# A change to a kernel

A Trainium2 kernel in Tile for eight cores. Each change is traced through the code before it is run; then its result is given, and at the end why.

## The inputs

From the reference program:

~~~python
D_MODEL = 1024
BATCH = 1
SEQ = 2048
DEPTH = 1
CHUNK = 64
POOL_WIDTH = D_MODEL // 2
POOL_WINDOWS = (2, 4, 8, 16)
N_POOL_GROUPS = len(POOL_WINDOWS)
POOL_GROUP = POOL_WIDTH // N_POOL_GROUPS
SB_WIDTH = D_MODEL - POOL_WIDTH
SB_HEAD_DIM = 64
SB_HEADS = SB_WIDTH // SB_HEAD_DIM
Q_BLOCK = 128
D_FF = 4 * D_MODEL
PLE_DIM = 256
IN_WIDTH = POOL_WIDTH + 3 * SB_WIDTH
EPS = 1e-6
kernel_name = "hybrid_pool_stickbreaking_block"
_drawn_inputs = setup_float32
def setup_float32(seed: int = 0) -> dict:
    key = jax.random.key(0)
    ks = jax.random.split(key, 20)
    f32 = jnp.float32
    def nrm(k, shape, fan_in):
        return jax.random.normal(k, shape, f32) * (fan_in ** -0.5)
    def gain(k, shape):
        return 1.0 + 0.05 * jax.random.normal(k, shape, f32)
    return {
        "x": jax.random.normal(ks[0], (BATCH, SEQ, D_MODEL), f32),
        "p": jax.random.normal(ks[1], (DEPTH, BATCH, SEQ, PLE_DIM), f32),
        "g_mix_pre": gain(ks[2], (DEPTH, D_MODEL)),
        "w_in": nrm(ks[3], (DEPTH, D_MODEL, IN_WIDTH), D_MODEL),
        "w_pool": nrm(ks[4], (DEPTH, N_POOL_GROUPS, POOL_GROUP, POOL_GROUP), POOL_GROUP),
        "pool_scale": gain(ks[5], (DEPTH, POOL_WIDTH)),
        "g_sb": gain(ks[6], (DEPTH, SB_WIDTH)),
        "w_out": nrm(ks[7], (DEPTH, D_MODEL, D_MODEL), D_MODEL),
        "g_mix_post": gain(ks[8], (DEPTH, D_MODEL)),
        "g_mlp_pre": gain(ks[9], (DEPTH, D_MODEL)),
        "w_up": nrm(ks[10], (DEPTH, D_MODEL, D_FF), D_MODEL),
        "w_down": nrm(ks[11], (DEPTH, D_FF, D_MODEL), D_FF),
        "g_mlp_post": gain(ks[12], (DEPTH, D_MODEL)),
        "w_ple_gate": nrm(ks[13], (DEPTH, D_MODEL, D_MODEL), D_MODEL),
        "w_ple_proj": nrm(ks[14], (DEPTH, PLE_DIM, D_MODEL), PLE_DIM),
        "g_ple": gain(ks[15], (DEPTH, D_MODEL)),
    }
def setup_float32(seed=0):
    import zlib
    import numpy as np
    out = dict(_drawn_inputs(seed))
    spreads = {}
    factors = {}
    for name, (base, spread) in spreads.items():
        noise = np.random.default_rng([zlib.crc32(name.encode()), seed]).standard_normal(out[name].shape)
        drawn = base * np.exp(spread * noise) if base else spread * noise
        out[name] = __import__('jax').numpy.asarray(drawn.astype(out[name].dtype))
    for name, factor in factors.items():
        out[name] = (out[name] * factor).astype(out[name].dtype)
    return out
def setup_inputs():
    return {k: jnp.asarray(v).astype(jnp.bfloat16) for k, v in setup_float32(0).items()}
~~~

## The kernel

This version passes the check below. Lines that stand in the diff are not repeated here, as marked.

~~~python
import numpy as np
import ml_dtypes
import concourse.bass as bass
from concourse import mybir
BF = mybir.dt.bfloat16
F32 = mybir.dt.float32
AF = mybir.ActivationFunctionType
ALU = mybir.AluOpType
GROUPS = [list(range(8))]
EPS = 1e-6
WINDOWS = (2, 4, 8, 16)
def input_shard_spec():
    return {}
def _tables():
    stat = np.zeros((128, 256), np.float32)
    stat[:, :128] = np.eye(128)
    t = np.arange(128)
    stat[:, 128:] = np.where(t[None, :] < t[:, None], 0.0, -30000.0)
    per = np.zeros((8, 128, 68), np.float32)
    for r in range(8):
        for g, w in enumerate(WINDOWS):
            cnt = np.minimum(128 * r + np.arange(16) + 1, w)
            per[r, :, g * 16:(g + 1) * 16] = (1.0 / cnt)[None, :]
        per[r, :, 64] = 1.0
        if r == 0:
            per[r, :16, 64] = 0.0
    return stat.astype(ml_dtypes.bfloat16), per
def kernel(tc, ins, outs):
    nc = tc.nc
    x, p, out = ins["x"], ins["p"], outs[0]
    stat_np, per_np = _tables()
    stat_d = nc.inline_tensor(stat_np, name="stat_tab")
    per_d = nc.inline_tensor(per_np, name="per_tab")
# ... lines 34 to 51 stand in the diff
        dmask = stat[:, 128:256]
        grow = cst.tile([24, 128], BF, name="grow")
        nc.scalar.dma_start(out=grow[0:8, :], in_=ins["g_mix_pre"][0].rearrange("(k p) -> k p", p=128))
        nc.scalar.dma_start(out=grow[8:16, :], in_=ins["g_mlp_pre"][0].rearrange("(k p) -> k p", p=128))
# ... lines 56 to 83 stand in the diff
        nc.gpsimd.memset(zero[:], 0.0)
# ... lines 85 to 143 stand in the diff
            cc.wait_inc(sem, i1 + i2, acquire=[rqk[T][:], rv[T][:]])
# ... lines 145 to 313 stand in the diff
~~~

## The check

Each version is built for the chip and then run in the instruction-level simulator with its race detector on. The run must end, and the outputs must be finite and agree with the reference within bounds. A version can fail by a data race, a semaphore race, a deadlock, NaN or inf, wrong values, a read of memory that it has not written, or a refusal by the build. The simulator fills memory that was never written with NaN and refuses most reads of bytes that still belong to an earlier tile. Tile gives a tile its slot at its first write; tiles of one tag take their slots in the order in which the code first writes them, while other ready work may be reordered; a deadlock over slots is found when the kernel is built.

## Change 1, to the kernel above

~~~diff
--- before.py
+++ after.py
@@ -34,18 +34,19 @@
     pid = nc.sync.partition_id()
     from contextlib import ExitStack
     with ExitStack() as st:
-        def pool(name, bufs=1):
-            return st.enter_context(tc.sbuf_pool(name=name, bufs=bufs))
-        cst = pool("cst")
+        cst = st.enter_context(tc.sbuf_pool(name="cst", bufs=1))
+        wk = st.enter_context(tc.sbuf_pool(name="wk", bufs=1))
+        big = st.enter_context(tc.sbuf_pool(name="big", bufs=1))
         ps = st.enter_context(tc.psum_pool(name="ps", bufs=1))
-        ring = pool("ring", 6)
-        wk = pool("wk")
+        SLOT = 8192
+        def place(slot, shape, dt, name, byte=0, bufs=1):
+            return big.tile(shape, dt, name=name, tag=name, bufs=bufs, offset=slot * SLOT + byte)
+        def psum(shape, dt, tag):
+            bufs = {"z": 2, "tr": 1, "o": 1, "acc": 1, "mm": 2}[tag]
+            return ps.tile(shape, dt, name=tag, tag=tag, bufs=bufs)
         xt = [cst.tile([128, 1024], BF, name=f"x{T}") for T in range(2)]
-        xh = wk.tile([32, 1024], BF, name="xh")
+        xh = place(4, [32, 1024], BF, "xh", 6144)
         nc.sync.dma_start(out=xt[0][:], in_=x[0, bass.ds(pid * 128, 128), :])
-        nc.sync.dma_start(out=xt[1][:], in_=x[0, bass.ds(pid * 128 + 1024, 128), :])
-        nc.sync.dma_start(out=xh[0:16, :], in_=x[0, bass.ds((pid * 128 + 2032) % 2048, 16), :])
-        nc.sync.dma_start(out=xh[16:32, :], in_=x[0, bass.ds(pid * 128 + 1008, 16), :])
         stat = cst.tile([128, 256], BF, name="stat")
         nc.scalar.dma_start(out=stat[:], in_=stat_d[:, :])
         ident = stat[:, 0:128]
@@ -56,28 +57,50 @@
         nc.scalar.dma_start(out=grow[16:20, :], in_=ins["g_sb"][0].rearrange("(k p) -> k p", p=128))
         nc.scalar.dma_start(out=grow[20:24, :], in_=ins["pool_scale"][0].rearrange("(k p) -> k p", p=128))
         w_in = ins["w_in"][0].rearrange("(k p) n -> p k n", p=128)
-        def wtile():
-            return ring.tile([128, 8, 512], BF, name="w", tag="w")
+        w_up = ins["w_up"][0].rearrange("(k p) n -> p k n", p=128)
+        w_dn = ins["w_down"][0].rearrange("(f j p) n -> f p j n", p=128, j=4)
+        w_gt = ins["w_ple_gate"][0].rearrange("(k p) n -> p k n", p=128)
         win = []
-        for lo in (512, 1024, 1536, 0):
-            w = wtile()
+        def load_win(lo, slot):
+            w = place(slot, [128, 8, 512], BF, f"win{slot}")
             nc.sync.dma_start(out=w[:], in_=w_in[:, :, lo:lo + 512])
             win.append(w)
+        load_win(512, 0)
+        nc.sync.dma_start(out=xt[1][:], in_=x[0, bass.ds(pid * 128 + 1024, 128), :])
+        load_win(1024, 1)
+        nc.sync.dma_start(out=xh[0:16, :], in_=x[0, bass.ds((pid * 128 + 2032) % 2048, 16), :])
+        nc.sync.dma_start(out=xh[16:32, :], in_=x[0, bass.ds(pid * 128 + 1008, 16), :])
         per = cst.tile([128, 68], F32, name="per")
         nc.sync.dma_start(out=per[:], in_=per_d[bass.ds(pid, 1), :, :].rearrange("o p c -> (o p) c"))
-        gbc = {}
-        for n in ("g_mix_post", "g_mlp_post", "g_ple"):
-            gbc[n] = cst.tile([128, 1024], BF, name=n)
-            nc.scalar.dma_start(out=gbc[n][:], in_=ins[n][0:1, :].partition_broadcast(128).rearrange("p o c -> p (o c)") if False else ins[n][0, :].partition_broadcast(128))
+        load_win(1536, 2)
+        load_win(0, 3)
         wpool = cst.tile([128, 4, 128], BF, name="wpool")
-        nc.scalar.dma_start(out=wpool[:], in_=ins["w_pool"][0].rearrange("g c d -> c g d"))
-        pt = [wk.tile([128, 256], BF, name=f"pt{T}") for T in range(2)]
+        nc.sync.dma_start(out=wpool[:], in_=ins["w_pool"][0].rearrange("g c d -> c g d"))
+        pt = [place(4, [128, 256], BF, f"pt{T}", 4608 + 512 * T) for T in range(2)]
         for T in range(2):
             nc.sync.dma_start(out=pt[T][:], in_=p[0, 0, bass.ds(pid * 128 + 1024 * T, 128), :])
-        wple = cst.tile([128, 2, 1024], BF, name="wple")
+        wple = place(6, [128, 2, 1024], BF, "wple")
         nc.sync.dma_start(out=wple[:], in_=ins["w_ple_proj"][0].rearrange("(k p) n -> p k n", p=128))
-        wout = cst.tile([128, 8, 1024], BF, name="wout")
+        gbc = {}
+        gbc["g_ple"] = place(6, [128, 1024], BF, "gple", 4096)
+        for n in ("g_mix_post", "g_mlp_post"):
+            gbc[n] = cst.tile([128, 1024], BF, name=n)
+        for n in ("g_ple", "g_mix_post", "g_mlp_post"):
+            nc.sync.dma_start(out=gbc[n][:], in_=ins[n][0, :].partition_broadcast(128))
+        wout = place(8, [128, 8, 1024], BF, "wout")
         nc.sync.dma_start(out=wout[:], in_=ins["w_out"][0].rearrange("(k p) n -> p k n", p=128))
+        def load_up(fc, slot, nm="u"):
+            w = place(slot, [128, 8, 512], BF, f"{nm}{fc}")
+            nc.sync.dma_start(out=w[:], in_=w_up[:, :, fc * 512:(fc + 1) * 512])
+            return w
+        def load_dn(fc, slot, nm="d"):
+            w = place(slot, [128, 4, 1024], BF, f"{nm}{fc}")
+            nc.sync.dma_start(out=w[:], in_=w_dn[fc])
+            return w
+        def load_gt(n, slot):
+            w = place(slot, [128, 8, 512], BF, f"gt{n}")
+            nc.sync.dma_start(out=w[:], in_=w_gt[:, :, n * 512:(n + 1) * 512])
+            return w
         mh = cst.tile([128, 8], F32, name="mh")
         nc.gpsimd.memset(mh[:], -0.5)
         zero = cst.tile([128, 1], F32, name="zero")
@@ -85,59 +108,54 @@
         rqk = [cst.tile([128, 8, 2, 128], BF, name=f"rqk{T}") for T in range(2)]
         rv = [cst.tile([128, 8, 64], BF, name=f"rv{T}") for T in range(2)]
         ro = [cst.tile([128, 8, 64], BF, name=f"ro{T}") for T in range(2)]
-        gat = [[cst.tile([128, 8, 512], BF, name=f"gat{T}{n}") for n in range(2)] for T in range(1)]
-        gat.append(gat[0])
         for T in range(2):
             nc.gpsimd.memset(rqk[T][64:128, :, :, :], 0.0)
-        def rms(src, n, scale, width=1):
-            P = src.shape[0]
-            junk = wk.tile([128, 1024], BF, name="junk", tag="junk", bufs=2)
-            ms = wk.tile([128, 1], F32, name="ms", tag="ms", bufs=4)
-            nc.scalar.activation(junk[0:P, 0:n], src, AF.Square, scale=scale, accum_out=ms[0:P, :])
-            rs = wk.tile([128, 1], F32, name="rs", tag="rs", bufs=4)
-            nc.gpsimd.tensor_scalar(out=rs[0:P, :], in0=ms[0:P, :], scalar1=EPS, scalar2=None, op0=ALU.add)
-            nc.gpsimd.tensor_tensor(out=rs[0:P, :], in0=rs[0:P, :], in1=mh[0:P, 0:1], op=ALU.pow)
-            return rs[0:P, :]
-        def psum(shape, dt, tag):
-            bufs = {"z": 2, "tr": 1, "o": 1, "acc": 1, "mm": 2}[tag]
-            return ps.tile(shape, dt, name=tag, tag=tag, bufs=bufs)
-        gp = psum([128, 24], BF, "tr")
-        nc.tensor.transpose(gp[:], grow[:], ident[0:24, 0:24])
+        def rsq(ms, w=1, scale2=None):
+            rs = wk.tile([128, 8], F32, name="rs", tag="rs", bufs=6)[0:ms.shape[0], 0:w]
+            nc.gpsimd.tensor_scalar(out=rs, in0=ms, scalar1=EPS, scalar2=None, op0=ALU.add)
+            nc.gpsimd.tensor_tensor(out=rs, in0=rs, in1=mh[0:ms.shape[0], 0:w], op=ALU.pow)
+            return rs
+        def square(src, n, scale, ms):
+            junk = wk.tile([128, 1024], BF, name="junk", tag="junk", bufs=1)
+            nc.scalar.activation(junk[0:src.shape[0], 0:n], src, AF.Square, scale=scale, accum_out=ms)
+        def msq():
+            return wk.tile([128, 2], F32, name="ms", tag="ms", bufs=6)
+        hnT = place(4, [128, 8, 288], BF, "hnT")
+        mqk = [place(5, [64, 8, 2, 128], BF, f"mqk{T}", 4096 * T) for T in range(2)]
+        mv = [place(6, [128, 8, 64], BF, f"mv{T}", 6144 + 1024 * T) for T in range(2)]
         gT = cst.tile([128, 24], F32, name="gT")
-        nc.vector.tensor_copy(gT[:], gp[:])
-        hnT = wk.tile([128, 8, 288], BF, name="hnT")
-        def norm_T(src, P, dst, gcol, mask=None):
-            rs = rms(src, 1024, 1.0 / 32)
+        def norm(src, P, mask=None):
+            ms = msq()
+            square(src, 1024, 1.0 / 32, ms[0:P, 0:1])
+            rs = rsq(ms[0:P, 0:1])
             if mask is not None:
                 nc.vector.tensor_mul(rs, rs, mask)
             hn = wk.tile([128, 1024], BF, name="hn", tag="hn", bufs=2)
             nc.vector.tensor_scalar(out=hn[0:P, :], in0=src, scalar1=rs, scalar2=None, op0=ALU.mult)
+            return hn
+        def norm_T(hn, P, dst):
             tp = psum([128, 8, 128], BF, "tr")
             for k in range(8):
                 nc.tensor.transpose(tp[:, k, 0:P], hn[0:P, k * 128:(k + 1) * 128], ident[0:P, 0:P])
-            if isinstance(dst, list):
-                for (lo, n, d) in dst:
-                    nc.vector.tensor_tensor(out=d, in0=tp[:, :, lo:lo + n], in1=gT[:, gcol:gcol + 8].unsqueeze(2).to_broadcast([128, 8, n]), op=ALU.mult)
-            else:
-                nc.vector.tensor_tensor(out=dst, in0=tp[:, :, 0:P], in1=gT[:, gcol:gcol + 8].unsqueeze(2).to_broadcast([128, 8, P]), op=ALU.mult)
+            for (lo, n, d) in dst:
+                nc.vector.tensor_tensor(out=d, in0=tp[:, :, lo:lo + n], in1=gT[:, 0:8].unsqueeze(2).to_broadcast([128, 8, n]), op=ALU.mult)
         colA = (16, 160)
-        mqk = [wk.tile([64, 8, 2, 128], BF, name=f"mqk{T}") for T in range(2)]
-        mv = [wk.tile([128, 8, 64], BF, name=f"mv{T}") for T in range(2)]
-        def qkv(T):
+        def qk(T, c):
             c0 = colA[T]
-            for c in range(2):
-                q4 = psum([128, 4, 128], F32, "mm")
-                for h in range(4):
-                    for k in range(8):
-                        nc.tensor.matmul(q4[:, h, :], lhsT=win[c][:, k, h * 128:(h + 1) * 128], rhs=hnT[:, k, c0:c0 + 128], start=(k == 0), stop=(k == 7))
-                mv_ = mqk[T][:, :, c, :].rearrange("p (j g) t -> p g j t", g=2)
-                nc.vector.tensor_copy(mv_[:, 0], q4[0:64])
-                nc.scalar.copy(mv_[:, 1], q4[64:128])
+            q4 = psum([128, 4, 128], F32, "mm")
+            for h in range(4):
+                for k in range(8):
+                    nc.tensor.matmul(q4[:, h, :], lhsT=win[c][:, k, h * 128:(h + 1) * 128], rhs=hnT[:, k, c0:c0 + 128], start=(k == 0), stop=(k == 7))
+            mv_ = mqk[T][:, :, c, :].rearrange("p (j g) t -> p g j t", g=2)
+            nc.vector.tensor_copy(mv_[:, 0], q4[0:64])
+            nc.scalar.copy(mv_[:, 1], q4[64:128])
+        def vproj(T):
+            c0 = colA[T]
             v = psum([128, 512], F32, "mm")
             for k in range(8):
                 nc.tensor.matmul(v[:], lhsT=hnT[:, k, c0:c0 + 128], rhs=win[2][:, k, :], start=(k == 0), stop=(k == 7))
             nc.vector.tensor_copy(mv[T][:], v[:].rearrange("p (h c) -> p h c", h=8))
-        om = [wk.tile([128, 8, 64], BF, name=f"om{T}") for T in range(2)]
+        om = [cst.tile([128, 8, 64], BF, name=f"om{T}") for T in range(2)]
         def send_qkv(cc, T, sem):
             i1 = cc.remote_dma_broadcast_einops(rqk[T][0:64].rearrange("p s c t -> p s (c t)"), mqk[T][:].rearrange("p s c t -> p s (c t)"), remote_sem=sem, rearrange="R p S f -> S p R f")
             i2 = cc.remote_dma_broadcast_einops(rv[T][:], mv[T][:], remote_sem=sem, rearrange="R p S f -> S p R f")
@@ -145,169 +163,329 @@
         def send_o(cc, T, sem):
             i2 = cc.remote_dma_broadcast_einops(ro[T][:], om[T][:], remote_sem=sem, rearrange="R p S f -> S p R f")
             cc.wait_inc(sem, i2, acquire=[ro[T][:]])
-        def send_out(cc, T, n, om_, sem):
-            i2 = cc.remote_dma_broadcast_einops(gat[T][n][:], om_[:], remote_sem=sem, repeat="R p f -> S p R f")
-            cc.wait_inc(sem, i2, acquire=[gat[T][n][:]])
-        def attend(T, r):
-            nkeys = 1024 * T + 128 * (r + 1)
-            R = wk.tile([128, 2049], F32, name="R", tag="R", bufs=2)
-            nc.gpsimd.memset(R[:, nkeys:nkeys + 1], 1.0)
-            pieces = [(T, r + 1)] + ([(0, 8)] if T else [])
-            o = psum([128, 64], F32, "o")
-            first = True
-            for pi, (Tk, nb) in enumerate(pieces):
-                base = 1024 * Tk
-                diag = pi == 0
-                for c0 in reversed(range(0, nb, 4)):
-                    c1 = min(c0 + 4, nb)
+        class Piece:
+            pass
+        def attention(after):
+            pieces = []
+            for T in range(2):
+                for r in range(8):
+                    blk = Piece()
+                    blk.R = blk.o = None
+                    lst = [(T, r + 1)] + ([(0, 8)] if T else [])
+                    for pi, (Tk, nb) in enumerate(lst):
+                        q = Piece()
+                        q.blk, q.T, q.r, q.Tk, q.nb = blk, T, r, Tk, nb
+                        q.first, q.last = pi == 0, pi == len(lst) - 1
+                        pieces.append(q)
+            osm = [wk.tile([128, 8, 64], F32, name=f"os{T}", tag="os", bufs=1) for T in range(1)] * 2
+            mso = [cst.tile([128, 8], F32, name=f"mso{T}") for T in range(2)]
+            def Z(q):
+                blk = q.blk
+                nkeys = 1024 * q.T + 128 * (q.r + 1)
+                if q.first:
+                    blk.R = wk.tile([128, 2049], F32, name="R", tag="R", bufs=2)
+                    nc.gpsimd.memset(blk.R[:, nkeys:nkeys + 1], 1.0)
+                R, base, n = blk.R, 1024 * q.Tk, q.nb * 128
+                for c0 in reversed(range(0, q.nb, 4)):
+                    c1 = min(c0 + 4, q.nb)
                     z = psum([128, 512], F32, "z")
-                    n = (c1 - c0) * 128
-                    has = diag and c1 == nb
-                    nc.tensor.matmul(z[:, 0:n], lhsT=rqk[T][:, r, 0, :], rhs=rqk[Tk][:, c0:c1, 1, :], start=True, stop=not has)
+                    w = (c1 - c0) * 128
+                    has = q.first and c1 == q.nb
+                    nc.tensor.matmul(z[:, 0:w], lhsT=rqk[q.T][:, q.r, 0, :], rhs=rqk[q.Tk][:, c0:c1, 1, :], start=True, stop=not has)
                     if has:
-                        nc.tensor.matmul(z[:, n - 128:n], lhsT=ident, rhs=dmask, start=False, stop=True)
-                    nc.scalar.activation(R[:, base + c0 * 128:base + c0 * 128 + n], z[:, 0:n], AF.Sigmoid, scale=-0.125)
-                n = nb * 128
+                        nc.tensor.matmul(z[:, w - 128:w], lhsT=ident, rhs=dmask, start=False, stop=True)
+                    nc.scalar.activation(R[:, base + c0 * 128:base + c0 * 128 + w], z[:, 0:w], AF.Sigmoid, scale=-0.125)
                 rv_ = R[:, base:base + n][:, ::-1]
-                nc.vector.tensor_tensor_scan(out=rv_, data0=rv_, data1=zero[:].to_broadcast([128, n]), initial=R[:, base + n:base + n + 1] if not diag else 1.0, op0=ALU.mult, op1=ALU.add)
-                a = wk.tile([128, 1024], BF, name="a", tag="a", bufs=2)
-                nc.gpsimd.tensor_tensor(out=a[:, 0:n], in0=R[:, base + 1:base + n + 1], in1=R[:, base:base + n], op=ALU.subtract)
+                nc.vector.tensor_tensor_scan(out=rv_, data0=rv_, data1=zero[:].to_broadcast([128, n]), initial=1.0 if q.first else R[:, base + n:base + n + 1], op0=ALU.mult, op1=ALU.add)
+                q.a = wk.tile([128, 1024], BF, name="a", tag="a", bufs=2)
+                nc.gpsimd.tensor_tensor(out=q.a[:, 0:n], in0=R[:, base + 1:base + n + 1], in1=R[:, base:base + n], op=ALU.subtract)
+            def TR(q):
                 tp = psum([128, 8, 128], BF, "tr")
-                for j in range(nb):
-                    nc.tensor.transpose(tp[:, j, :], a[:, j * 128:(j + 1) * 128], ident)
-                aT = wk.tile([128, 8, 128], BF, name="aT", tag="aT", bufs=2)
-                nc.scalar.copy(aT[:, 0:nb, :], tp[:, 0:nb, :])
-                for j in range(nb):
-                    last = pi == len(pieces) - 1 and j == nb - 1
-                    nc.tensor.matmul(o[:], lhsT=aT[:, j, :], rhs=rv[Tk][:, j, :], start=first, stop=last)
-                    first = False
-            os_ = wk.tile([128, 64], F32, name="os", tag="os", bufs=2)
-            nc.vector.tensor_copy(os_[:], o[:])
-            rs = rms(os_[:], 64, 0.125)
-            nc.vector.tensor_scalar(out=om[T][:, r, :], in0=os_[:], scalar1=rs, scalar2=None, op0=ALU.mult)
+                for j in range(q.nb):
+                    nc.tensor.transpose(tp[:, j, :], q.a[:, j * 128:(j + 1) * 128], ident)
+                q.aT = wk.tile([128, 8, 128], BF, name="aT", tag="aT", bufs=2)
+                nc.scalar.copy(q.aT[:, 0:q.nb, :], tp[:, 0:q.nb, :])
+            def AV(q):
+                blk, T, r = q.blk, q.T, q.r
+                if q.first:
+                    blk.o = psum([128, 64], F32, "o")
+                for j in range(q.nb):
+                    nc.tensor.matmul(blk.o[:], lhsT=q.aT[:, j, :], rhs=rv[q.Tk][:, j, :], start=q.first and j == 0, stop=q.last and j == q.nb - 1)
+                if q.last:
+                    os_ = osm[T]
+                    nc.vector.tensor_copy(os_[:, r, :], blk.o[:])
+                    square(os_[:, r, :], 64, 0.125, mso[T][:, r:r + 1])
+                    ends = {3: 0, 7: 4} if T == 0 else {3: 0, 6: 4, 7: 7}
+                    if r in ends:
+                        lo = ends[r]
+                        rs = rsq(mso[T][:, lo:r + 1], r + 1 - lo)
+                        nc.vector.tensor_tensor(out=om[T][:, lo:r + 1, :], in0=os_[:, lo:r + 1, :], in1=rs.unsqueeze(2).to_broadcast([128, r + 1 - lo, 64]), op=ALU.mult)
+                    if r == 7:
+                        after(T)
+            steps, nA = [], None
+            N = len(pieces)
+            steps.append((pieces[0].nb * 128, lambda: Z(pieces[0])))
+            steps.append((pieces[1].nb * 128, lambda: Z(pieces[1])))
+            for i in range(N + 1):
+                if i + 2 < N:
+                    steps.append((pieces[i + 2].nb * 128, lambda i=i: Z(pieces[i + 2])))
+                if i < N:
+                    steps.append((pieces[i].nb * 128, lambda i=i: TR(pieces[i])))
+                if i >= 1:
+                    steps.append((pieces[i - 1].nb * 64, lambda i=i: AV(pieces[i - 1])))
+                    if pieces[i - 1].T == 0 and pieces[i - 1].r == 7:
+                        nA = len(steps)
+            return steps, nA
         ypT = cst.tile([128, 4, 256], BF, name="ypT")
-        def pool_mix():
-            uT = wk.tile([128, 4, 288], F32, name="uT")
-            for g in range(4):
-                u = psum([128, 288], F32, "mm")
-                for k in range(8):
-                    nc.tensor.matmul(u[:], lhsT=win[3][:, k, g * 128:(g + 1) * 128], rhs=hnT[:, k, :], start=(k == 0), stop=(k == 7))
-                nc.scalar.copy(uT[:, g, :], u[:])
-            for g in range(4):
-                w = WINDOWS[g]
-                cur = uT[:, g, :].rearrange("p (b t) -> p b t", b=2)
-                s = 1
-                while s < w:
-                    nxt = wk.tile([128, 2, 144], F32, name="win", tag="win", bufs=2)
-                    lo = 2 * s - 1
-                    nc.gpsimd.tensor_tensor(out=nxt[:, :, lo:144], in0=cur[:, :, lo:144], in1=cur[:, :, lo - s:144 - s], op=ALU.add)
-                    cur = nxt
-                    s *= 2
-                d = wk.tile([128, 2, 128], BF, name="d", tag="d", bufs=2)
-                uv = uT[:, g, :].rearrange("p (b t) -> p b t", b=2)
-                nc.vector.scalar_tensor_tensor(out=d[:], in0=cur[:, :, 16:144], scalar=1.0 / w, in1=uv[:, :, 16:144], op0=ALU.mult, op1=ALU.subtract)
-                f = wk.tile([128, 16], F32, name="f16", tag="f16", bufs=2)
-                nc.vector.tensor_mul(f[:], cur[:, 0, 16:32], per[:, g * 16:(g + 1) * 16])
-                nc.vector.tensor_sub(d[:, 0, 0:16], f[:], uv[:, 0, 16:32])
-                y = psum([128, 256], F32, "mm")
-                nc.tensor.matmul(y[:], lhsT=wpool[:, g, :], rhs=d[:].rearrange("p b t -> p (b t)"), start=True, stop=True)
-                nc.vector.tensor_scalar(out=ypT[:, g, :], in0=y[:], scalar1=gT[:, 20 + g:21 + g], scalar2=None, op0=ALU.mult)
+        uT = place(7, [128, 4, 288], F32, "uT")
+        def u_proj(g):
+            u = psum([128, 288], F32, "mm")
+            for k in range(8):
+                nc.tensor.matmul(u[:], lhsT=win[3][:, k, g * 128:(g + 1) * 128], rhs=hnT[:, k, :], start=(k == 0), stop=(k == 7))
+            nc.scalar.copy(uT[:, g, :], u[:])
+        dd = {}
+        def pool_win(g):
+            w = WINDOWS[g]
+            cur = uT[:, g, :].rearrange("p (b t) -> p b t", b=2)
+            s = 1
+            while s < w:
+                nxt = place(7, [128, 2, 144], F32, "win", 4608, bufs=2)
+                lo = 2 * s - 1
+                nc.gpsimd.tensor_tensor(out=nxt[:, :, lo:144], in0=cur[:, :, lo:144], in1=cur[:, :, lo - s:144 - s], op=ALU.add)
+                cur = nxt
+                s *= 2
+            d = place(7, [128, 2, 128], BF, "dpool", 6912, bufs=2)
+            uv = uT[:, g, :].rearrange("p (b t) -> p b t", b=2)
+            nc.vector.scalar_tensor_tensor(out=d[:], in0=cur[:, :, 16:144], scalar=1.0 / w, in1=uv[:, :, 16:144], op0=ALU.mult, op1=ALU.subtract)
+            f = wk.tile([128, 16], F32, name="f16", tag="f16", bufs=2)
+            nc.vector.tensor_mul(f[:], cur[:, 0, 16:32], per[:, g * 16:(g + 1) * 16])
+            nc.vector.tensor_sub(d[:, 0, 0:16], f[:], uv[:, 0, 16:32])
+            dd[g] = d
+        def pool_mm(g):
+            y = psum([128, 256], F32, "mm")
+            nc.tensor.matmul(y[:], lhsT=wpool[:, g, :], rhs=dd[g][:].rearrange("p b t -> p (b t)"), start=True, stop=True)
+            nc.vector.tensor_scalar(out=ypT[:, g, :], in0=y[:], scalar1=gT[:, 20 + g:21 + g], scalar2=None, op0=ALU.mult)
         e = [cst.tile([128, 1024], BF, name=f"e{T}") for T in range(2)]
-        def ple(T):
+        pTs = {}
+        def ple_T(T):
             tp = psum([128, 2, 128], BF, "tr")
             for k in range(2):
                 nc.tensor.transpose(tp[:, k, :], pt[T][:, k * 128:(k + 1) * 128], ident)
-            pT = wk.tile([128, 2, 128], BF, name="pT", tag="pT")
+            pT = wk.tile([128, 2, 128], BF, name="pT", tag="pT", bufs=2)
             nc.vector.tensor_copy(pT[:], tp[:])
+            pTs[T] = pT
+        def ple_mm(T):
             pe = psum([128, 1024], F32, "acc")
+            ms = msq()
             for n in range(2):
                 for k in range(2):
-                    nc.tensor.matmul(pe[:, n * 512:(n + 1) * 512], lhsT=pT[:, k, :], rhs=wple[:, k, n * 512:(n + 1) * 512], start=(k == 0), stop=(k == 1))
-            rs = rms(pe[:], 1024, 1.0 / 32)
+                    nc.tensor.matmul(pe[:, n * 512:(n + 1) * 512], lhsT=pTs[T][:, k, :], rhs=wple[:, k, n * 512:(n + 1) * 512], start=(k == 0), stop=(k == 1))
+            square(pe[:], 1024, 1.0 / 32, ms[:, 0:1])
+            rs = rsq(ms[:, 0:1])
             nc.vector.scalar_tensor_tensor(out=e[T][:], in0=pe[:], scalar=rs, in1=gbc["g_ple"][:], op0=ALU.mult, op1=ALU.mult)
-        w_up = ins["w_up"][0].rearrange("(k p) n -> p k n", p=128)
-        w_dn = ins["w_down"][0].rearrange("(f j p) n -> f p j n", p=128, j=4)
-        w_gt = ins["w_ple_gate"][0].rearrange("(k p) n -> p k n", p=128)
         ht = [cst.tile([128, 1024], F32, name=f"h{T}") for T in range(2)]
-        def resid(T, acc, g, base):
-            rs = rms(acc[:], 1024, 1.0 / 32)
-            tmp = wk.tile([128, 1024], F32, name="tmp", tag="tmp")
-            nc.vector.scalar_tensor_tensor(out=tmp[:], in0=acc[:], scalar=rs, in1=gbc[g][:], op0=ALU.mult, op1=ALU.mult)
-            nc.vector.tensor_add(ht[T][:], tmp[:], base)
-        def mix(T):
-            tp = psum([128, 4, 128], BF, "tr")
-            rof = ro[T][:].rearrange("p h c -> p (h c)")
-            for k in range(4):
-                nc.tensor.transpose(tp[:, k, :], rof[:, k * 128:(k + 1) * 128], ident)
-            ysT = wk.tile([128, 4, 128], BF, name="ysT", tag="ysT")
-            nc.vector.tensor_tensor(out=ysT[:], in0=tp[:], in1=gT[:, 16:20].unsqueeze(2).to_broadcast([128, 4, 128]), op=ALU.mult)
-            acc = psum([128, 1024], F32, "acc")
+        srs = [cst.tile([128, 1], F32, name=f"srs{T}") for T in range(2)]
+        state = [Piece(), Piece()]
+        H = (slice(0, 512), slice(512, 1024))
+        def resid(T, acc, ms, g, base, s=None):
+            m1 = wk.tile([128, 1], F32, name="m1", tag="m1", bufs=4)
+            nc.vector.tensor_add(m1[:], ms[:, 0:1], ms[:, 1:2])
+            if s is not None:
+                nc.vector.tensor_scalar(out=m1[:], in0=m1[:], scalar1=s, scalar2=s, op0=ALU.mult, op1=ALU.mult)
+            rs = rsq(m1[:])
+            if s is not None:
+                rs2 = wk.tile([128, 1], F32, name="m1", tag="m1", bufs=4)
+                nc.vector.tensor_mul(rs2[:], rs, s)
+                rs = rs2[:]
+            hb = wk.tile([128, 1024], BF, name="hn", tag="hn", bufs=2)
             for n in range(2):
+                tmp = wk.tile([128, 512], F32, name="tmp", tag="tmp", bufs=2)
+                nc.vector.scalar_tensor_tensor(out=tmp[:], in0=acc[:, H[n]], scalar=rs, in1=gbc[g][:, H[n]], op0=ALU.mult, op1=ALU.mult)
+                nc.vector.tensor_add(ht[T][:, H[n]], tmp[:], base[:, H[n]])
+                nc.scalar.copy(hb[:, H[n]], ht[T][:, H[n]])
+            return hb
+        def tpose(T, gcol=None):
+            hb = state[T].hb
+            hT = wk.tile([128, 8, 128], BF, name="h2T", tag="h2T", bufs=2)
+            tp = psum([128, 8, 128], BF, "tr")
+            for n in range(2):
+                for k in range(4 * n, 4 * n + 4):
+                    nc.tensor.transpose(tp[:, k, :], hb[:, k * 128:(k + 1) * 128], ident)
+                ks = slice(4 * n, 4 * n + 4)
+                if gcol is None:
+                    nc.scalar.copy(hT[:, ks, :], tp[:, ks, :])
+                else:
+                    nc.vector.tensor_tensor(out=hT[:, ks, :], in0=tp[:, ks, :], in1=gT[:, gcol + 4 * n:gcol + 4 * n + 4].unsqueeze(2).to_broadcast([128, 4, 128]), op=ALU.mult)
+            state[T].hT = hT
+        def mix_steps(T):
+            s = state[T]
+            def ys():
+                tp = psum([128, 4, 128], BF, "tr")
+                rof = ro[T][:].rearrange("p h c -> p (h c)")
+                for k in range(4):
+                    nc.tensor.transpose(tp[:, k, :], rof[:, k * 128:(k + 1) * 128], ident)
+                s.ysT = wk.tile([128, 4, 128], BF, name="ysT", tag="ysT")
+                nc.vector.tensor_tensor(out=s.ysT[:], in0=tp[:], in1=gT[:, 16:20].unsqueeze(2).to_broadcast([128, 4, 128]), op=ALU.mult)
+            def half(n):
+                if n == 0:
+                    s.acc = psum([128, 1024], F32, "acc")
+                    s.ms = msq()
                 for k in range(8):
-                    l = ypT[:, k, T * 128:(T + 1) * 128] if k < 4 else ysT[:, k - 4, :]
-                    nc.tensor.matmul(acc[:, n * 512:(n + 1) * 512], lhsT=l, rhs=wout[:, k, n * 512:(n + 1) * 512], start=(k == 0), stop=(k == 7))
-            resid(T, acc, "g_mix_post", xt[T][:])
-        def mlp(T):
-            h2T = wk.tile([128, 8, 128], BF, name="h2T", tag="h2T", bufs=2)
-            norm_T(ht[T][:], 128, h2T[:], 8)
-            acc = psum([128, 1024], F32, "acc")
-            for fc in range(8):
-                wu = wtile()
-                nc.sync.dma_start(out=wu[:], in_=w_up[:, :, fc * 512:(fc + 1) * 512])
-                m = psum([128, 4, 128], F32, "mm")
-                for j in range(4):
+                    l = ypT[:, k, T * 128:(T + 1) * 128] if k < 4 else s.ysT[:, k - 4, :]
+                    nc.tensor.matmul(s.acc[:, H[n]], lhsT=l, rhs=wout[:, k, H[n]], start=(k == 0), stop=(k == 7))
+                square(s.acc[:, H[n]], 512, 1.0 / 32, s.ms[:, n:n + 1])
+                if n == 1:
+                    s.hb = resid(T, s.acc, s.ms, "g_mix_post", xt[T])
+                    ms = msq()
+                    square(ht[T][:], 1024, 1.0 / 32, ms[:, 0:1])
+                    nc.gpsimd.tensor_scalar(out=srs[T][:], in0=ms[:, 0:1], scalar1=EPS, scalar2=None, op0=ALU.add)
+                    nc.gpsimd.tensor_tensor(out=srs[T][:], in0=srs[T][:], in1=mh[:, 1:2], op=ALU.pow)
+            return [(512, ys), (4096, lambda: half(0)), (4096, lambda: half(1))]
+        def mlp_steps(T, order, weights):
+            s = state[T]
+            steps = [(1024, lambda: tpose(T, 8))]
+            ms_, ts_ = {}, {}
+            def up(i, half):
+                fc = order[i]
+                wu = weights[fc][0]
+                if half == 0:
+                    ms_[i] = psum([128, 4, 128], F32, "mm")
+                m = ms_[i]
+                for j in (0, 1) if half == 0 else (2, 3):
                     for k in range(8):
-                        nc.tensor.matmul(m[:, j, :], lhsT=wu[:, k, j * 128:(j + 1) * 128], rhs=h2T[:, k, :], start=(k == 0), stop=(k == 7))
-                r_ = wk.tile([128, 4, 128], BF, name="relu", tag="relu", bufs=2)
-                nc.scalar.activation(r_[:], m[:], AF.Relu)
-                mT = wk.tile([128, 4, 128], BF, name="mT", tag="mT", bufs=3)
-                nc.vector.tensor_mul(mT[:], r_[:], r_[:])
-                wd = wtile()
-                nc.sync.dma_start(out=wd[:].rearrange("p k n -> p (k n)").rearrange("p (j n) -> p j n", j=4), in_=w_dn[fc])
-                wdv = wd[:].rearrange("p k n -> p (k n)").rearrange("p (j n) -> p j n", j=4)
-                for j in range(4):
-                    for n in range(2):
-                        nc.tensor.matmul(acc[:, n * 512:(n + 1) * 512], lhsT=mT[:, j, :], rhs=wdv[:, j, n * 512:(n + 1) * 512], start=(fc == 0 and j == 0), stop=(fc == 7 and j == 3))
-            resid(T, acc, "g_mlp_post", ht[T][:])
-        def gate(cc, T, sems):
-            hb = wk.tile([128, 1024], BF, name="hn", tag="hn", bufs=2)
-            nc.scalar.copy(hb[:], ht[T][:])
-            tp = psum([128, 8, 128], BF, "tr")
-            for k in range(8):
-                nc.tensor.transpose(tp[:, k, :], hb[:, k * 128:(k + 1) * 128], ident)
-            h3T = wk.tile([128, 8, 128], BF, name="h2T", tag="h2T", bufs=2)
-            nc.vector.tensor_copy(h3T[:], tp[:])
-            for n in range(2):
-                wg = wtile()
-                nc.sync.dma_start(out=wg[:], in_=w_gt[:, :, n * 512:(n + 1) * 512])
+                        nc.tensor.matmul(m[:, j, :], lhsT=wu[:, k, j * 128:(j + 1) * 128], rhs=s.hT[:, k, :], start=(k == 0), stop=(k == 7))
+                if half == 1:
+                    r_ = wk.tile([128, 4, 128], BF, name="relu", tag="relu", bufs=2)
+                    nc.scalar.activation(r_[:], m[:], AF.Relu)
+                    ts_[i] = wk.tile([128, 4, 128], BF, name="mT", tag="mT", bufs=3)
+                    nc.vector.tensor_mul(ts_[i][:], r_[:], r_[:])
+            def down(i, half):
+                fc = order[i]
+                wd = weights[fc][1]
+                last = i == len(order) - 1
+                if i == 0 and half == 0:
+                    s.acc = psum([128, 1024], F32, "acc")
+                    s.ms = msq()
+                pairs = [(j, half) for j in range(4)] if last else [(j, n) for j in (2 * half, 2 * half + 1) for n in range(2)]
+                for j, n in pairs:
+                    nc.tensor.matmul(s.acc[:, H[n]], lhsT=ts_[i][:, j, :], rhs=wd[:, j, H[n]], start=(i == 0 and j == 0), stop=(last and j == 3))
+                if last:
+                    square(s.acc[:, H[half]], 512, 1.0 / 32, s.ms[:, half:half + 1])
+                    if half == 1:
+                        s.hb = resid(T, s.acc, s.ms, "g_mlp_post", ht[T], s=srs[T][:])
+            n = len(order)
+            for i in range(n + 1):
+                for half in range(2):
+                    if i < n:
+                        steps.append((2048, lambda i=i, half=half: up(i, half)))
+                for half in range(2):
+                    if i >= 1:
+                        steps.append((2048, lambda i=i, half=half: down(i - 1, half)))
+            return steps
+        ob = [[cst.tile([128, 512], BF, name=f"ob{T}{n}") for n in range(2)] for T in range(2)]
+        def gate_steps(T, wg, after):
+            s = state[T]
+            def g_(n):
                 g = psum([128, 512], F32, "mm")
                 for k in range(8):
-                    nc.tensor.matmul(g[:], lhsT=h3T[:, k, :], rhs=wg[:, k, :], start=(k == 0), stop=(k == 7))
+                    nc.tensor.matmul(g[:], lhsT=s.hT[:, k, :], rhs=wg[n][:, k, :], start=(k == 0), stop=(k == 7))
                 gs = wk.tile([128, 512], BF, name="gs", tag="gs", bufs=2)
                 nc.scalar.activation(gs[:], g[:], AF.Sigmoid)
-                sl = slice(n * 512, (n + 1) * 512)
-                nc.vector.tensor_mul(gs[:], gs[:], e[T][:, sl])
-                ob = wk.tile([128, 512], BF, name="ob", tag="ob", bufs=2)
-                nc.vector.tensor_add(ob[:], gs[:], ht[T][:, sl])
-                send_out(cc, T, n, ob, sems[n])
-                nc.sync.dma_start(out=out[0, T * 1024:(T + 1) * 1024, sl].rearrange("(r p) c -> p r c", p=128), in_=gat[T][n][:])
-        norm_T(xt[0][:], 128, hnT[:, :, 16:144], 0)
-        norm_T(xt[1][:], 128, hnT[:, :, 160:288], 0)
-        norm_T(xh[:], 32, [(0, 16, hnT[:, :, 0:16]), (16, 16, hnT[:, :, 144:160])], 0, mask=per[0:32, 64:65])
+                nc.vector.tensor_mul(gs[:], gs[:], e[T][:, H[n]])
+                nc.vector.tensor_add(ob[T][n][:], gs[:], ht[T][:, H[n]])
+                after(n)
+            return [(1024, lambda: tpose(T)), (4096, lambda: g_(0)), (4096, lambda: g_(1))]
+        def merge(*tracks):
+            items = []
+            for ti, (steps, lo, hi) in enumerate(tracks):
+                tot = sum(c for c, _ in steps) or 1
+                acc = 0
+                for i, (c, f) in enumerate(steps):
+                    items.append((lo + (hi - lo) * acc / tot, ti, i, f))
+                    acc += c
+            items.sort(key=lambda t: t[:3])
+            for it in items:
+                it[3]()
+        PEO = {mybir.EngineType.PE}
+        st.enter_context(tc.manual_schedule(engines=PEO))
+        gp = psum([128, 24], BF, "tr")
+        nc.tensor.transpose(gp[:], grow[:], ident[0:24, 0:24])
+        nc.vector.tensor_copy(gT[:], gp[:])
+        hnA = norm(xt[0][:], 128)
+        norm_T(hnA, 128, [(0, 128, hnT[:, :, 16:144])])
         with tc.collective(replica_groups=GROUPS, sems=2, shared_outs=[rqk[0][:], rqk[1][:], rv[0][:], rv[1][:]]) as cc:
-            for T in range(2):
-                qkv(T)
-                send_qkv(cc, T, cc.sems[T])
-        pool_mix()
-        for T in range(2):
-            ple(T)
+            hnB = norm(xt[1][:], 128)
+            qk(0, 0)
+            norm_T(hnB, 128, [(0, 128, hnT[:, :, 160:288])])
+            qk(0, 1)
+            vproj(0)
+            send_qkv(cc, 0, cc.sems[0])
+            hnH = norm(xh[:], 32, mask=per[0:32, 64:65])
+            qk(1, 0)
+            norm_T(hnH, 32, [(0, 16, hnT[:, :, 0:16]), (16, 16, hnT[:, :, 144:160])])
+            qk(1, 1)
+            vproj(1)
+            send_qkv(cc, 1, cc.sems[1])
+        W = {}
+        W[0] = (load_up(0, 10), load_dn(0, 11))
+        W[1] = (load_up(1, 12), load_dn(1, 13))
         with tc.collective(replica_groups=GROUPS, sems=2, shared_outs=[ro[0][:], ro[1][:]]) as cc:
-            for T in range(2):
-                for r in range(8):
-                    attend(T, r)
-                send_o(cc, T, cc.sems[T])
-        for T in range(2):
-            mix(T)
-            mlp(T)
-            with tc.collective(replica_groups=GROUPS, sems=2, shared_outs=[gat[T][0][:], gat[T][1][:]]) as cc:
-                gate(cc, T, cc.sems)
+            ple_T(0)
+            ple_T(1)
+            for g in range(4):
+                u_proj(g)
+            for g in range(4):
+                pool_win(g)
+            ple_mm(0)
+            W[2] = (load_up(2, 0), load_dn(2, 1))
+            steps, nA = attention(lambda T: send_o(cc, T, cc.sems[T]))
+            fill = [(256, lambda g=g: pool_mm(g)) for g in range(4)] + [(2048, lambda: ple_mm(1))]
+            merge((steps[:nA], 0, 1), (fill, 0.05, 0.6))
+            W[3] = (load_up(3, 2), load_dn(3, 3))
+            W[4] = (load_up(4, 4), load_dn(4, 5))
+            W[5] = (load_up(5, 6), load_dn(5, 7))
+            pend = {}
+            def late(k):
+                if k == "u6":
+                    W[6] = (load_up(6, 10), load_dn(6, 11))
+                elif k == "u7":
+                    W[7] = (load_up(7, 12), load_dn(7, 13))
+                elif k == "g":
+                    pend["g"] = [load_gt(0, 0), load_gt(1, 1)]
+            m_ = mlp_steps(0, list(range(8)), W)
+            m_.insert(1 + 2 + 4, (0, lambda: late("u6")))
+            m_.insert(1 + 2 + 4 + 1 + 4, (0, lambda: late("u7")))
+            m_.insert(1 + 2 + 4 + 1 + 4 + 1 + 4, (0, lambda: late("g")))
+            tailA = mix_steps(0)
+            merge((steps[nA:], 0, 1), (tailA, 0.17, 0.27), (m_, 0.37, 1.12))
+        wg = pend["g"]
+        gA = gate_steps(0, wg, lambda n: None)
+        gA[0][1]()
+        for c, f in mix_steps(1):
+            f()
+        gA[1][1]()
+        WB = dict(W)
+        WB[0] = (load_up(0, 8, "ru"), load_dn(0, 9, "rd"))
+        mB = mlp_steps(1, [7, 6, 5, 4, 3, 0, 1, 2], WB)
+        cut = 1 + 2 + 4
+        for c, f in mB[:cut]:
+            f()
+        WB[1] = (load_up(1, 12, "ru"), load_dn(1, 13, "rd"))
+        for c, f in mB[cut:cut + 4]:
+            f()
+        WB[2] = (load_up(2, 10, "ru"), load_dn(2, 11, "rd"))
+        for c, f in mB[cut + 4:cut + 16]:
+            f()
+        gat = [[place(4, [128, 8, 512], BF, "gatA0"), place(5, [128, 8, 512], BF, "gatA1")], [place(6, [128, 8, 512], BF, "gatB0"), place(7, [128, 8, 512], BF, "gatB1")]]
+        def send_out(cc, T, n, sem):
+            i2 = cc.remote_dma_broadcast_einops(gat[T][n][:], ob[T][n][:], remote_sem=sem, repeat="R p f -> S p R f")
+            cc.wait_inc(sem, i2, acquire=[gat[T][n][:]])
+            nc.sync.dma_start(out=out[0, T * 1024:(T + 1) * 1024, H[n]].rearrange("(r p) c -> p r c", p=128), in_=gat[T][n][:])
+        with tc.collective(replica_groups=GROUPS, sems=4, shared_outs=[gat[T][n][:] for T in range(2) for n in range(2)]) as cc:
+            send_out(cc, 0, 0, cc.sems[0])
+            for c, f in mB[cut + 16:]:
+                f()
+            gA[2][1]()
+            send_out(cc, 0, 1, cc.sems[1])
+            for c, f in gate_steps(1, wg, lambda n: send_out(cc, 1, n, cc.sems[2 + n])):
+                f()
~~~

### Trace

1. Hunks in order.
 - Pools: `ring` is replaced by `big`, whose tiles get a fixed byte through `offset=slot * SLOT + byte`, SLOT 8192. `psum` moves up unchanged.
 - Loads are reordered onto the sync queue. Ring weights become `load_up/load_dn/load_gt` with slots.
 - `rms` is split into `square`/`rsq`. `norm`, `qk` and `vproj` are separated. `gat` leaves `cst`.
 - Attention becomes steps Z/TR/AV over 24 pieces, with shared `osm` and `mso`.
 - Pool, PLE, mix, MLP and gate become steps. `srs` defers the MLP norm scale.
 - `manual_schedule` fixes PE order, `merge` interleaves, and the final collective has four sems.

2. Do tiles overlap inside a slot? Slot 4: hnT is 8*288*2 = 4608, pt 4608–5632, xh 6144–8192. Slot 5: two mqk of 4096. Slot 6: wple 4096, gple to 6144, mv 6144–8192. Slot 7: uT 4608, two `win` of 1152 reach 6912, two `dpool` of 512 reach 7936. `wout` is 16384, slots 8 and 9. Simultaneously live tiles are disjoint.

3. Space, in bytes.
 - `big`: 14*8192 = 114688.
 - `cst`: xt 4096, stat 512, grow 256, per 272, wpool 1024, gbc 4096, mh and zero 64, rqk 8192, rv+ro+om 6144, gT+mso+srs about 224, ypT 2048, e 4096, ht 8192, ob 4096: about 43312.
 - `wk`: rs+ms 384, junk 2048, hn 4096, os 2048, R about 16448, a 4096, aT 4096, f16+m1 256, pT 1024, tmp 4096, h2T 4096, ysT 1024, relu 2048, mT 3072, gs 2048: about 50880.
 - The sum is 208880. The Trainium skill's SBUF page leaves 224 − 16 KiB, about 208 KiB, so about 4 KiB remains. It fits, narrowly.

4. PSUM: z 2, tr 1 (8*128*2 = 2 KiB), o 1, acc 2, mm 2 make 8 banks. In `down`, n selects one of acc's two banks, and `start=(i == 0 and j == 0)` falls once per bank, while `stop` falls at the last j of the last trip. The groups in q4 and m finish one after another before the next start, so by the skill's PSUM page the cleared bits do no harm.

5. Attention slots under fixed PE order: can Z(i+2), ahead of TR(i), block it? Z(2)'s matmuls need z, freed by the sigmoid into R. The third R needs R(0), freed when GpSimd writes a(0). Neither needs TR(0). Only a(2) waits for TR(0), and a(2) feeds TR(2), which is later. In the middle, Z(10) precedes TR(8) and AV(7); its R needs an older block's subtraction, whose `a` slot was freed by an earlier TR. aT(i) needs AV(i-2), already issued. The last pieces add no Z. No cycle.

6. `dpool` has two buffers, but `for g in range(4): pool_win(g)` traces four windows before any `pool_mm`. Does d(2) deadlock? d(2) waits for pool_mm(0), a PE step in `fill` starting at 0.05. That needs d(0), wpool, mm and the PE steps before it: ple_mm(0) and early Z. Those use Vector scans and GpSimd subtractions, which are ready work of other tags and may pass the waiting d(2) and the `win` writes of window 3. pool_mm(0) needs nothing from d(2), and uT's slot is reloaded only later, by W[5]. The cycle is absent provided ready work may pass, which is the stated rule.

7. Attention values: `osm = [...] * 2` is one tile for both T. T=0's final read (r=7, lo=4) is traced before T=1's first write, so the overwrite is a tracked dependency. `ends` covers 0–3, 4–7 for T=0 and 0–3, 4–6, 7 for T=1. The second piece starts its scan from R[:,1024], the last value of the first piece's reversed scan.

8. MLP weights in slots.
 - m_ index 7 comes after down(0): u6/d6 over slots 10/11 (u0/d0). Index 12, after down(1): u7/d7 over 12/13. Index 17, after down(2): gt0/gt1 over 0/1.
 - For T=1 the order is 7,6,5,4,3,0,1,2. ru0/rd0 take slots 8/9 after the last `wout` read in mix_steps(1). At cut 7 down of 7 is done, freeing 12/13. Four steps on, down of 6 frees 10/11.
 - At cut+16, steps up to index 22 have run, which covers down of 5, 4 and 3. Slots 4–7 are therefore finished when `gat` takes them.

9. Could a peer write `gat` while this core still reads u4, d4, u5 or d5? All four are in `shared_outs` of a collective traced after those reads, and the peers wait for its ready signals. The code that orders those signals behind release of the overlapped tiles is in the builder and is not printed; the local reads precede it in trace order. `ob` has four separate tiles, so no send source is overwritten.

10. MLP scale: omitting the norm scale s gives y' with y = s²y'. The code forms m1 = ms'·s², rs = (m1+eps)^-0.5 and multiplies by s, giving y'/sqrt(ms') apart from eps. Exact normalization gives the same, because the scale cancels. With h of order one the eps difference is negligible. `mh[:, 1:2]` is -0.5.

11. Carried tiles: state[0].hT for gA[2] is the second h2T. The third, mB's tpose, takes the first's slot, and the fourth comes after gA[2] in PE order. hn likewise: each hb is transposed before two further hn writes. `ms` column 1 is read only in `resid`, after both halves wrote it. `s.acc` from mix is consumed by `resid` before down(0) takes acc: tailA ends at 0.27 and m_ begins at 0.37.

12. First reads: hnT columns 0–15, 16–143, 144–159 and 160–287 are all written before `u_proj`. `qk(1, …)` reads 160:288, written by norm_T(hnB). `W[6]`, `W[7]` and `pend["g"]` are set by steps sorted ahead of their users. GpSimd touches only SBUF: ms, rs, mh, R, a, win. Each Vector operation has at most one PSUM tensor input.

13. Cross-core progress: `ys` for T=0 waits on PE for ro[0], whose send follows AV of r=7 on every core and needs no later PE step. Final sends need slots 4–7 released, which earlier PE steps do.

14. Weighing: no certain fault was found. The riskiest new access is the remote write into `gat` over weight slots, closed by `for c, f in mB[cut + 4:cut + 16]` running before `shared_outs=[gat[T][n][:] …]`. Next come the two-buffer `dpool` and the narrow space. The forecast is a pass; a slot deadlock is the most likely alternative.

Verdict before the run: it passes the check (chance of passing: 76 in 100).

### Result

The version passed the check.

## Why change 1 passed

A near version read memory that it had not written, or went out of bounds:

~~~text
concourse.bass_interp.WorkerFailure: Worker process crashed during simulation: 4 (exit code 1), 5 (exit code 1)
Worker 4 raised RuntimeError: Attempt to read data for sbuf tensor ob01_177 (id: 49) accessed memory that's uninitialized
(The other workers' errors are in this exception's `raised`, and on stderr.)
~~~

From that version to this one:

~~~diff
--- before.py
+++ after.py
@@ -483,9 +483,9 @@
             nc.sync.dma_start(out=out[0, T * 1024:(T + 1) * 1024, H[n]].rearrange("(r p) c -> p r c", p=128), in_=gat[T][n][:])
         with tc.collective(replica_groups=GROUPS, sems=4, shared_outs=[gat[T][n][:] for T in range(2) for n in range(2)]) as cc:
-            for n in range(2):
-                send_out(cc, 0, n, cc.sems[n])
+            send_out(cc, 0, 0, cc.sems[0])
             for c, f in mB[cut + 16:]:
                 f()
             gA[2][1]()
+            send_out(cc, 0, 1, cc.sems[1])
             for c, f in gate_steps(1, wg, lambda n: send_out(cc, 1, n, cc.sems[2 + n])):
                 f()
~~~

The send that could most easily have broken is that of `ob[0][1]`. Its only writer is `nc.vector.tensor_add(ob[T][n][:], gs[:], ht[T][:, H[n]])` inside `g_(1)`, and for T=0 this is traced by `gA[2][1]()`. `g_(0)` runs earlier, through `gA[1][1]()` ahead of the collective, so `send_out(cc, 0, 0, cc.sems[0])` has a written source at once. The other half does not.

The near version looped `send_out(cc, 0, n, cc.sems[n])` over both halves before `gA[2][1]()`. The n=1 broadcast then read a tile with no earlier writer in trace order, so no dependency could hold it back. The message names `ob01`, which is `name=f"ob{T}{n}"` with T=0 and n=1.

Here `send_out(cc, 0, 1, cc.sems[1])` follows `gA[2][1]()`, so the read comes after the add. `cc.wait_inc` would not help: it declares a count for later uses of `gat` and orders nothing about the push's local source. For T=1 the order is built in, because `after(n)` is called after the add within `g_`.

The deciding rule comes from the code and the message: a tile must be written, in trace order, before a send reads it.

On a chip. No chip run of this version is shown, and a pass in the simulator leaves that open.

The trace in hindsight. The forecast was right. No step decided the point on which the near version failed: step 9 checked only that the four `ob` tiles are not overwritten, and step 12's first reads leave `ob` out. Step 11 placed `gA[2]` only for its h2T slot.

Step 10's algebra agrees with the code. Step 12's list of what GpSimd touches is incomplete, since `uT`, `m1`, `mso` and `srs`, among others, are missing from it; these are SBUF tiles too, so its point stands. Step 3's sum of 208880 and step 8's indices 7, 12, 17 and 22 recount correctly.

Step 9 rested on builder code that is not printed, and step 6 on other ready work passing a blocked `dpool` write. The pass settles the narrow space and the `dpool` slots, which the build decides, and for the simulator the `gat` reuse.

To carry over. When compute steps are split into closures and interleaved with sends, find for each send the call that writes its source tile and check that this call is traced before the send, separately for each half.
